# A change to a kernel

A Trainium2 kernel in Tile for eight cores. Each change is traced through the code before it is run; then its result is given, and at the end why.

## The inputs

From the reference program:

~~~python
D_MODEL = 1024
BATCH = 1
SEQ = 2048
DEPTH = 1
N_MIXERS = 2
N_LRU = (DEPTH + N_MIXERS - 1) // N_MIXERS
N_SSD = DEPTH // N_MIXERS
CONV_W = 4
EPS = 1e-6
LRU_WIDTH = D_MODEL
LRU_HEADS = 8
LRU_BLOCK = LRU_WIDTH // LRU_HEADS
LRU_C = 8.0
SSD_D_INNER = 2 * D_MODEL
SSD_HEAD_DIM = 64
SSD_HEADS = SSD_D_INNER // SSD_HEAD_DIM
SSD_GROUPS = 4
SSD_HPG = SSD_HEADS // SSD_GROUPS
SSD_STATE = 128
SSD_CHUNK = 128
SSD_CONV_DIM = SSD_D_INNER + 2 * SSD_GROUPS * SSD_STATE
SSD_IN_DIM = SSD_D_INNER + SSD_CONV_DIM + SSD_HEADS
N_EXPERTS = 16
N_EXPERT_GROUPS = 4
EXPERTS_PER_GROUP = N_EXPERTS // N_EXPERT_GROUPS
TOP_K = 2
D_EXPERT = D_MODEL // 4
kernel_name = "hybrid_rglru_ssd_grouped_moe_adaln"
~~~

The reference program's inputs, by name, type and shape, before any split over the cores:

~~~text
x: bfloat16 [1, 2048, 1024]
c: bfloat16 [1, 1024]
ada_w: bfloat16 [1, 1024, 6144]
ada_b: bfloat16 [1, 6144]
norm1_g: bfloat16 [1, 1024]
norm2_g: bfloat16 [1, 1024]
lru_w_in: bfloat16 [1, 1024, 2048]
lru_conv_w: bfloat16 [1, 4, 1024]
lru_conv_b: bfloat16 [1, 1024]
lru_wa: bfloat16 [1, 8, 128, 128]
lru_ba: bfloat16 [1, 1024]
lru_wx: bfloat16 [1, 8, 128, 128]
lru_bx: bfloat16 [1, 1024]
lru_lambda: bfloat16 [1, 1024]
lru_w_out: bfloat16 [1, 1024, 1024]
ssd_w_in: bfloat16 [0, 1024, 5152]
ssd_conv_w: bfloat16 [0, 4, 3072]
ssd_conv_b: bfloat16 [0, 3072]
ssd_dt_bias: bfloat16 [0, 32]
ssd_a_log: bfloat16 [0, 32]
ssd_d: bfloat16 [0, 32]
ssd_norm_g: bfloat16 [0, 2048]
ssd_w_out: bfloat16 [0, 2048, 1024]
router_w: bfloat16 [1024, 16]
router_b: bfloat16 [16]
moe_w_gate: bfloat16 [1, 16, 1024, 256]
moe_w_up: bfloat16 [1, 16, 1024, 256]
moe_w_down: bfloat16 [1, 16, 256, 1024]
final_norm_g: bfloat16 [1024]
~~~

## The kernel

This version passes the check below. Parts that the changes do not touch are left out, as marked.

~~~python
import math
import concourse.bass as bass
from concourse.libnrt import PhysicalAddress, get_dma_mask_from_physical, logical_to_physical_core_id
from concourse import mybir
BF = mybir.dt.bfloat16
F32 = mybir.dt.float32
I32 = mybir.dt.int32
AF = mybir.ActivationFunctionType
OP = mybir.AluOpType
AX = mybir.AxisListType
EIGHT = ("core_a", "core_b", "hbm")
GROUPS = [list(range(8))]
EPS = 1e-6
TILES = (6, 14)
BATCHES = (2, 2, 1, 1, 1, 1, 1, 1)
# ... lines 16 to 25 left out
def kernel(tc, ins, outs):
# ... lines 27 to 31 left out
    V, S, G, T = nc.vector, nc.scalar, nc.gpsimd, nc.tensor
    ET = mybir.EngineType
    with (
        tc.sbuf_pool(name="const", bufs=1) as cp,
        tc.sbuf_pool(name="wts", bufs=1) as wp,
        tc.sbuf_pool(name="big", bufs=1) as bp,
        tc.sbuf_pool(name="small", bufs=2) as sp,
        tc.tile_pool(name="dr", bufs=1, space=bass.MemoryType.DRAM) as dp,
        tc.psum_pool(name="ps", bufs=4) as pp,
        tc.psum_pool(name="pa", bufs=2) as ap_,
        tc.psum_pool(name="pt", bufs=2) as tp,
        tc.manual_schedule(engines={ET.PE, ET.Activation, ET.DVE, ET.Pool, ET.SP}),
    ):
        def bank(name):
            return pp.tile([128, 512], F32, name=name, tag="bank")
        def abank(name):
            return ap_.tile([128, 512], F32, name=name, tag="acc")
# ... lines 49 to 55 left out
        mx_pool = tc.sbuf_pool(name="mx", bufs=1)
# ... lines 57 to 79 left out
        G.memset(identf[:], 1.0)
        G.affine_select(out=identf[:], in_=identf[:], compare_op=OP.is_equal, fill=0.0, base=0, pattern=[[-1, 128]], channel_multiplier=1)
# ... lines 82 to 97 left out
        for n, nm in ((0, "lru_conv_w"), (4, "lru_conv_b"), (5, "lru_ba"), (6, "lru_bx"), (7, "lru_lambda")):
            src = ins[nm][0] if n == 0 else ins[nm][:, :]
            (G if n in (4, 5, 6) else nc.sync).dma_start(out=rowsB[n : n + src.shape[0], :], in_=src)
# ... lines 101 to 113 left out
        def rstd_from(ss, name):
            ms = sp.tile([128, 1], F32, name=f"ms_{name}", tag="ms")
            V.tensor_scalar(ms[:], ss, 1.0 / 1024, EPS, OP.mult, OP.add)
            r = sp.tile([128, 1], F32, name=f"r_{name}", tag="rstd")
            G.tensor_tensor(r[:], ms[:], mhalf[:], OP.pow)
# ... lines 119 to 127 left out
        def send_in(cc, sems, o, i, **kw):
            r = sems.pop(0)
# ... lines 130 to 139 left out
        def mod_cols(w, brow, name):
            mps = bank(f"modp{name}")
# ... lines 142 to 148 left out
        def normed(h):
            junk = sp.tile([128, 1024], BF, name="junk", tag="junk", bufs=1)
            ss = sp.tile([128, 1], F32, name="ss", tag="ss")
            S.activation(junk[:], xt[h][:], AF.Square, accum_out=ss[:])
            r = rstd_from(ss[:], f"n1{h}")
            xn = sp.tile([128, 1024], BF, name="xn", tag="xn")
# ... lines 155 to 157 left out
        with tc.collective(replica_groups=GROUPS, shared_outs=[hA[0][:], hA[1][:], modA[:]], sems=5, stream="a") as cc:
            sems = list(cc.sems)
            def gather_x(h, xn, between=None):
# ... lines 161 to 164 left out
                for q in range(2):
                    V.tensor_copy(own[:, q], pt[:, :, q * 64 : q * 64 + 64])
                    send_in(cc, sems, hA[h][:, q].rearrange("p (r f) -> p r f", r=8), own[:, q].rearrange("p k t -> p (k t)"), repeat="R p f -> S p R f")
                    if between is not None and q == 0:
# ... lines 169 to 171 left out
            def flip_x(h):
                pt = pp.tile([128, 8, 128], BF, name=f"xT{h}", tag="bank")
# ... lines 174 to 180 left out
            def send_mod():
                mA = mod_cols(adaA, adabA, "A")
                send_in(cc, sems, modA[:], mA[:], repeat="R p f -> S p R f")
# ... lines 184 to 187 left out
            for _ in range(2):
                wp_ = bank("wp_")
                T.matmul(wp_[:], lhsT=win[:, 0, 1, :], rhs=win[:, 0:4, 1, :], start=True, stop=True)
            gather_x(1, xn1)
        mid = tc.collective(replica_groups=GROUPS, shared_outs=[g12[:], modB[:], Vall[:], yr[0][:], yr[1][:], x1d[:, :], meta[:]], sems=11, stream="r")
        rcc = mid.__enter__()
        rsems = list(rcc.sems)
        iota = cp.tile([128, 128], I32, name="iota")
        G.iota(iota[:], pattern=[[1, 128]], base=0, channel_multiplier=0)
        pidx = cp.tile([128, 1], I32, name="pidx")
        G.iota(pidx[:], pattern=[[1, 1]], base=0, channel_multiplier=1)
        qi = cp.tile([128, 16], I32, name="qi")
        G.iota(qi[:], pattern=[[1024, 2], [64, 8]], base=0, channel_multiplier=0)
        thi = cp.tile([128, 8, 4, 17], I32, name="thi")
        G.iota(thi[:], pattern=[[0, 8], [0, 4], [128, 17]], base=0, channel_multiplier=0)
        trif = cp.tile([128, 128], F32, name="trif")
        G.memset(trif[:], 1.0)
        G.affine_select(out=trif[:], in_=trif[:], compare_op=OP.is_ge, fill=0.0, base=0, pattern=[[1, 128]], channel_multiplier=-1)
        ltg = cp.tile([128, 4, 4], F32, name="ltg")
        G.memset(ltg[:], 1.0)
        G.affine_select(out=ltg[:], in_=ltg[:], compare_op=OP.is_gt, fill=0.0, base=0, pattern=[[1, 4], [-1, 4]], channel_multiplier=0)
        condr = mp.tile([128, 8, 128], BF, name="condr")
        G.tensor_copy(condr[:], cond[:, :, None].to_broadcast([128, 8, 128]))
        thr = cp.tile([128, 8, 4, 17], F32, name="thr")
        G.tensor_copy(thr[:], thi[:])
        G.affine_select(out=thr[:, 0:4], in_=thr[:, 0:4], compare_op=OP.is_gt, fill=1e9, base=0, pattern=[[1, 4], [-1, 4], [0, 17]], channel_multiplier=0)
        G.affine_select(out=thr[:, 4:8], in_=thr[:, 4:8], compare_op=OP.is_equal, fill=1e9, base=0, pattern=[[1, 4], [-1, 4], [0, 17]], channel_multiplier=0)
# ... lines 215 to 217 left out
        for _ in range(3):
            wp_ = bank("wp_")
# ... lines 220 to 230 left out
        def scaled_in(t):
            for k in range(8):
                V.tensor_scalar(wins[:, k, t], win[:, k, t], a1[:, k : k + 1], None, OP.mult)
            bps = bank("bps")
# ... lines 235 to 262 left out
        def inproj(s, t):
            if t:
                p = tp.tile([128, 512], F32, name="px", tag="tbank")
            else:
                p = pgs[s] = bank("pg")
# ... lines 268 to 274 left out
        def gelu(s):
            gel[s] = mp.tile([128, 512], BF, name="gel", bufs=4)
            S.activation(gel[s][:], pgs[s][:], AF.Gelu_apprx_tanh, bias=binc[:, 0:1])
        def conv(s):
            c0 = s * 512
            pc = bank("pc")
# ... lines 281 to 283 left out
        def biased(s):
            pc = pcs[s]
            xbs[s] = mp.tile([128, 512], BF, name="xb", bufs=2)
            V.tensor_scalar(xbs[s][:], pc[:], cols[:, 20:21], None, OP.add)
        def gates(s):
            pr, pi = abank("pr"), abank("pi")
            T.matmul(pr[:], lhsT=wax[:, 0, :], rhs=xbs[s][:], start=True, stop=True)
            T.matmul(pi[:], lhsT=wax[:, 1, :], rhs=xbs[s][:], start=True, stop=True)
            prs[s] = (pr, pi)
        def tanhs(s):
            pr, pi = prs[s]
            trs[s] = mp.tile([128, 512], F32, name="tr", bufs=2)
            ti = mp.tile([128, 512], BF, name="ti", bufs=2)
            S.activation(trs[s][:], pr[:], AF.Tanh, scale=0.5, bias=hba[:, 0:1])
            S.activation(ti[:], pi[:], AF.Tanh, scale=0.5, bias=hba[:, 1:2])
            tis[s] = ti
        def gated(s):
            ti = tis[s]
            ixs[s] = mp.tile([128, 512], BF, name="ix", bufs=2)
            V.scalar_tensor_tensor(ixs[s][:], ti[:], 1.0, xbs[s][:], OP.add, OP.mult)
        def decay(s):
            avs[s] = mp.tile([128, 512], F32, name="av", bufs=2)
            S.activation(avs[s][:], trs[s][:], AF.Exp, scale=c1[:], bias=c1b[:])
        def squared(s):
            ws[s] = mp.tile([128, 512], F32, name="w", bufs=2)
            V.scalar_tensor_tensor(ws[s][:], avs[s][:], 1.0 - 2.0**-23, avs[s][:], OP.min, OP.mult)
        def sqrt(s):
            S.activation(ws[s][:], ws[s][:], AF.Ln, scale=-1.0, bias=1.0)
            sqs[s] = mp.tile([128, 512], BF, name="sq", bufs=2)
            S.activation(sqs[s][:], ws[s][:], AF.Exp, scale=0.5, bias=lnh[:])
        hss = {}
        def bv(s):
            b = mp.tile([128, 512], BF, name="bv", bufs=2)
            V.tensor_tensor(b[:], ixs[s][:], sqs[s][:], OP.mult)
            return b
        def scan(s, b):
            hss[s] = mp.tile([128, 512], BF, name="hs", bufs=2)
# ... lines 321 to 328 left out
        def table(name):
            S.preload_act_table_set(name)
        LNEXP, GELU, SILU = "natural_log_exp_and_others", "gelu_apprx_tanh_and_others", "silu_and_others"
        table(GELU)
# ... lines 333 to 354 left out
        first = xbr[0:1, 3:4]
        gate(adaG[0:1, 0, 0:1], first)
        nc.sync.dma_start(out=adaG[:], in_=adaw[:, :, bass.ds(goff, 256)])
        gate(adaB[0:1, 0, 0:1], first)
        nc.sync.dma_start(out=adaB[:], in_=adaw[:, :, bass.ds(pid * 256 + 3072, 256)])
        gate(wown[0:1, 0:1], first)
        nc.sync.dma_start(out=wown[:], in_=ins["lru_w_out"][0, bass.ds(pid * 128, 128), :])
        load_out(0, first)
        load_out(1, first)
# ... lines 364 to 377 left out
        table(LNEXP)
# ... lines 379 to 387 left out
        tki_ = cp.tile([128, 2], I32, name="tki_")
# ... lines 389 to 396 left out
        p31i = cp.tile([128, 1], I32, name="p31i")
# ... lines 398 to 414 left out
        gps = bank("gps")
# ... lines 416 to 430 left out
        table(GELU)
# ... lines 432 to 439 left out
        wt = pp.tile([128, 8, 128], BF, name="wt", tag="bank")
# ... lines 441 to 469 left out
        g1p = bank("g1p")
# ... lines 471 to 481 left out
        table(LNEXP)
        vps = bank("vps")
# ... lines 484 to 488 left out
        lbp = bank("lbp")
# ... lines 490 to 492 left out
        xp = bank("xp")
# ... lines 494 to 506 left out
        for g, k in ((1, 0), (1, 1), (2, 0)):
            fold_g2(g, k, G)
# ... lines 509 to 511 left out
        def residual(h, n):
            if n == 0:
                x1bs[h] = bp.tile([128, 1024], BF, name=f"x1b{h}")
                ss2s[h] = sp.tile([128, 2], F32, name="ss2")
                lps[h] = abank("lp")
            x1b, lp = x1bs[h], lps[h]
            po = bank("po")
            for k in range(8):
                T.matmul(po[:], lhsT=yr[h][:, k, :], rhs=wout[:, k, n * 512 : n * 512 + 512], start=(k == 0), stop=(k == 7))
# ... lines 521 to 523 left out
            pos_[h, n] = po
        def add_residual(h, n):
            x1b, po = x1bs[h], pos_[h, n]
            c = slice(n * 512, n * 512 + 512)
            t1 = sp.tile([128, 512], F32, name="t1")
            V.tensor_tensor(t1[:], po[:], g12[:, 0, c], OP.mult)
            V.tensor_tensor(x1b[:, c], t1[:], xt[h][:, c], OP.add)
        def squares(h, n):
            c = slice(n * 512, n * 512 + 512)
            junk = sp.tile([128, 1024], BF, name="junk", tag="junk", bufs=1)
# ... lines 534 to 537 left out
        def route(h, fill=()):
            fill = list(fill)
            lp, ss2 = lps[h], ss2s[h]
            ss = sp.tile([128, 1], F32, name="ss", tag="ss")
            V.tensor_reduce(ss[:], ss2[:], AX.X, OP.add)
            r = sp.tile([128, 1], F32, name=f"r_n2{h}", tag="rstd")
            S.activation(r[:], ss[:], AF.Ln, scale=1.0 / 1024, bias=epst[:])
            S.activation(r[:], r[:], AF.Exp, scale=-0.5)
            lg = sp.tile([128, 16], F32, name="lg")
# ... lines 547 to 552 left out
            nm = sp.tile([128, 1], F32, name="nm")
            V.tensor_reduce(nm[:], lg[:], AX.X, OP.max, negate=True)
            e = sp.tile([128, 4, 4], F32, name="e")
# ... lines 556 to 560 left out
            gt = sp.tile(shp, F32, name="gt4")
            ge = sp.tile(shp, F32, name="ge4")
# ... lines 563 to 565 left out
            mt = mts[h] = sp.tile([128, 10], BF, name="mt")
# ... lines 567 to 573 left out
            rk = sp.tile([128, 4, 4], F32, name="rk4")
            V.tensor_reduce(rk[:], gt[:], AX.X, OP.add)
            yield
            top = sp.tile([128, 4, 4], F32, name="top")
            V.scalar_tensor_tensor(top[:], rk[:], 1.5, e[:], OP.is_lt, OP.mult)
            yield
            gs = sp.tile([128, 4], F32, name="gs")
            V.tensor_reduce(gs[:], top[:], AX.X, OP.add)
            yield
            gm = sp.tile([128, 1], F32, name="gm")
            V.tensor_reduce(gm[:], gs[:], AX.X, OP.max)
            yield
            eq = sp.tile([128, 4], F32, name="eq")
# ... lines 587 to 589 left out
            cum = sp.tile([128, 4], F32, name="cum")
            V.tensor_tensor_scan(cum[:], ones[:, 0:4], eq[:], 0.0, OP.mult, OP.add)
            yield
            ohf = sp.tile([128, 4], F32, name="ohf")
# ... lines 594 to 598 left out
            g4 = sp.tile([128, 4], F32, name="g4")
# ... lines 600 to 604 left out
        def run(*gens):
            todo = [[g, 0] for g in gens]
            while todo:
                for it in list(todo):
# ... lines 609 to 634 left out
        bv2 = bv(2)
        scan(2, bv2)
        add_residual(0, 1)
        squares(0, 1)
        load_up(3, 0, x1bs[0][0:1, 512:513])
        out_gate(2)
        bv3 = bv(3)
        def second_half():
            scan(3, bv3)
            yield
            out_gate(3)
            exchange(1)
            send_rows(0, 0)
            yield
        run(second_half(), route(0, ((2, 1),)))
        send_rows(0, 1)
        load_up(3, 1, mts[0][0:1, 0:1])
        fold_g2(3, 0)
        fold_g2(3, 1)
        for _ in range(9):
            wp_ = bank("wp_")
            T.matmul(wp_[:], lhsT=ident[:], rhs=hss[2][:], start=True, stop=True)
        for n in range(2):
            residual(1, n)
        add_residual(1, 0)
        squares(1, 0)
        for n, t in fgs.items():
            gate(t[0:1, 0:1], x1bs[1][0:1, 0:1])
            gate(t[32 * n : 32 * n + 1, 0:1], x1bs[1][32 * n : 32 * n + 1, 0:1])
            for m in range(2):
                nc.sync.dma_start(out=t[32 * n * m : 32 * n * m + 32 * n, :], in_=ins["final_norm_g"][m * 512 : m * 512 + 512].rearrange("(o n) -> o n", o=1).to_broadcast([32 * n, 512]))
        def rest_of_second():
            yield 3
            add_residual(1, 1)
            squares(1, 1)
            yield 5
            yield from route(1)
        mx_pool.__exit__(None, None, None)
        with tc.sbuf_pool(name="moe", bufs=1) as kp:
            rA = bp.tile([128, 8, 1024], BF, name="rA", tag="H0")
            rB = kp.tile([128, 2, 1024], BF, name="rB")
            recv = [rA[:, j] for j in range(8)] + [rB[:, j] for j in range(2)]
            ogA = bp.tile([128, 8, 1024], BF, name="ogA", tag="H1")
            ogB = wp.tile([128, 8, 1024], BF, name="ogB", tag="W")
            ogC = kp.tile([128, 4, 1024], BF, name="ogC")
            ogs = [ogA[:, 0:4], ogA[:, 4:8], ogB[:, 0:2], ogB[:, 2:4], ogB[:, 4:6], ogB[:, 6:8], ogC[:, 0:2], ogC[:, 2:4]]
# ... lines 681 to 686 stand in the diff
                m = meta[:, 0:Q]
                oh = (m[:, :, 0:4] if ps == 0 else left[:]).rearrange("p q g -> p g q")
                cps = bank("cps")
                W = 4 * Q
                tot = cps[:, 0:W].rearrange("p (g q) -> p g q", g=4)
                cmt = cps[:, W : 2 * W].rearrange("p (g q) -> p g q", g=4)
                yield "cps"
                T.matmul(tot, lhsT=ones[:], rhs=oh, start=True, stop=True)
                T.matmul(cmt, lhsT=trim[:], rhs=oh, start=True, stop=True)
                inc = kp.tile([128, 4, Q], F32, name=f"inc{ps}")
                V.tensor_tensor_scan(inc[:].rearrange("p g q -> p (g q)"), (rst1, rst0)[ps][:].rearrange("p g q -> p (g q)"), cps[:, 0:W], 0.0, OP.mult, OP.add)
                yield
                R, I0, I1 = ((8, 1, 9), (4, 0, 16))[ps]
                cmp = kp.tile([128, R, 4, I1 - I0], F32, name=f"cmp{ps}")
                V.tensor_tensor(cmp[:], inc[:, None, :, Q - 1 : Q].to_broadcast([128, R, 4, I1 - I0]), thr[:, 0:R, :, I0:I1], (OP.is_ge, OP.is_gt)[ps])
                yield
                base = kp.tile([128, R], F32, name=f"base{ps}")
                V.tensor_reduce(base[:], cmp[:].rearrange("p r g i -> p r (g i)"), AX.X, OP.add)
                yield
                rank_ = kp.tile([128, 4, Q], F32, name=f"rank{ps}")
                V.tensor_tensor(rank_[:], cmt, inc[:], OP.add)
                yield
                pm = kp.tile([128, 4, Q], F32, name=f"pm{ps}")
                V.scalar_tensor_tensor(pm[:], base[:, 0:4, None].to_broadcast([128, 4, Q]), 128.0, rank_[:], OP.mult, OP.add)
                yield
                if ps == 0:
                    lim = kp.tile([128, 4], F32, name="lim")
                    lim2 = kp.tile([128, 4], F32, name="lim2")
                    V.tensor_scalar(lim[:], base[:, 0:4], -128.0, 128.0 * NT, OP.mult, OP.add)
                    yield
                    V.scalar_tensor_tensor(lim2[:], base[:, 4:8], 128.0, lim[:], OP.mult, OP.min)
                    ok = kp.tile([128, 4, Q], F32, name="ok")
                    V.tensor_tensor(ok[:], rank_[:], lim2[:, :, None].to_broadcast([128, 4, Q]), OP.is_le)
                    yield
                    V.tensor_tensor(ok[:], ok[:], oh, OP.mult)
                    yield
                    V.tensor_tensor(pm[:], pm[:], ok[:], OP.mult)
                    yield
                else:
                    V.tensor_tensor(pm[:], pm[:], oh, OP.mult)
                    yield
                pos = kp.tile([128, Q], F32, name=f"pos{ps}")
                V.tensor_reduce(pos[:], pm[:].rearrange("p g q -> p q g"), AX.X, OP.add)
                yield
                posi = kp.tile([128, Q], I32, name=f"posi{ps}")
                V.tensor_scalar(posi[:], pos[:], -1.0, None, OP.add)
                yield
                hl = kp.tile([128, 2, Q], I32, name=f"hl{ps}")
# ... lines 735 to 738 left out
                hlb = kp.tile([128, 2, Q], BF, name=f"hlb{ps}")
                V.tensor_copy(hlb[:], hl[:])
                yield
                ahot = kp.tile([128, Q, NT], BF, name=f"ahot{ps}")
                V.tensor_tensor(ahot[:], iotab[:, None, 0:NT].to_broadcast([128, Q, NT]), hlb[:, 0, :, None].to_broadcast([128, Q, NT]), OP.is_equal)
                yield
                val = kp.tile([128, Q, 6], BF, name=f"val{ps}")
                G.tensor_copy(val[:, :, 0:1], m[:, :, bass.ds(4 + eid, 1)])
                G.tensor_copy(val[:, :, 1], tkf[:, 0:1].to_broadcast([128, Q]))
                G.tensor_copy(val[:, :, 2], tokB[:, 0:Q])
                G.tensor_copy(val[:, :, 3:5], m[:, :, 8:10])
                G.memset(val[:, :, 5:6], -4096.0)
                rr = kp.tile([128, Q, NT, 6], BF, name=f"rr{ps}")
                G.tensor_tensor(rr[:], ahot[:, :, :, None].to_broadcast([128, Q, NT, 6]), val[:, :, None, :].to_broadcast([128, Q, NT, 6]), OP.mult)
                bhot = kp.tile([128, Q, 128], BF, name=f"bhot{ps}")
                for q in range(0, Q, 8):
                    V.tensor_tensor(bhot[:, q : q + 8], iotab[:, None, :].to_broadcast([128, 8, 128]), hlb[:, 1, q : q + 8, None].to_broadcast([128, 8, 128]), OP.is_equal)
                    yield
                yield "srt"
                srt = bank("srt")
                for q in range(Q):
                    T.matmul(srt[:, 0 : NT * 6], lhsT=bhot[:, q, :], rhs=rr[:, q].rearrange("p t v -> p (t v)"), start=(q == 0), stop=(q == Q - 1))
                sv = kp.tile([128, NT, 6], F32, name=f"sv{ps}")
                V.tensor_copy(sv[:].rearrange("p t v -> p (t v)"), srt[:, 0 : NT * 6])
                yield
                me = kp.tile([128, NJ, 6], F32, name=f"me{ps}")
                V.tensor_copy(me[:], sv[:].rearrange("p (j h) v -> p h j v", h=2)[:, bass.ds(half, 1), :, :].rearrange("p o j v -> p (o j) v"))
                yield
                tki = kp.tile([128, NJ], I32, name=f"tki{ps}")
                V.tensor_tensor(tki[:], me[:, :, 1], me[:, :, 2], OP.add)
                d = ds[ps] = dict(me=me, tki=tki, sv=sv, x1=x1d[0:1024, :] if ps == 0 else x1d[:, :])
                yield "tki"
                rs = kp.tile([128, NJ], F32, name=f"rs{ps}")
                V.tensor_tensor(rs[:], me[:, :, 3], me[:, :, 4], OP.add)
                yield
                mine = iotab[0:1, 0:NT].rearrange("p (j h) -> p h j", h=2)[:, bass.ds(half, 1), :].rearrange("p o j -> p j o")
                cmg = kp.tile([1, NJ, 3], F32, name=f"cmg{ps}")
                V.tensor_tensor(cmg[:], mine.to_broadcast([1, NJ, 3]), base[0:1, None, 1:4].to_broadcast([1, NJ, 3]), OP.is_ge)
                yield
                nsf = kp.tile([1, NJ], F32, name=f"nsf{ps}")
                V.tensor_reduce(nsf[:], cmg[:], AX.X, OP.add)
                yield
                ns = kp.tile([1, NJ], I32, name=f"ns{ps}")
                V.tensor_copy(ns[:], nsf[:])
                yield
# ... lines 784 to 789 stand in the diff
            def final_index(ps):
                d, NT = ds[ps], TILES[ps]
                tg = kp.tile([128, NT], F32, name=f"tg{ps}")
                V.tensor_reduce(tg[:], d["sv"][:, :, 1:3], AX.X, OP.add)
                ts = kp.tile([128, NT], I32, name=f"ts{ps}")
                V.scalar_tensor_tensor(ts[:], d["sv"][:, :, 5], 4096.0, tg[:], OP.add, OP.add)
                c = sum(TILES[:ps])
                nc.sync.dma_start(out=tsd[c : c + NT, :].rearrange("t p -> p t"), in_=ts[:])
                for b, nr in enumerate(BATCHES):
                    c = 2 * sum(BATCHES[:b]) - sum(TILES[:ps])
                    if nr == 1 and 0 <= c < NT:
                        tis2[b] = ts[:, c : c + 2]
            def batch_index(b):
                ti = kp.tile([128, 4], I32, name=f"ti{b}")
                tis2[b] = ti[:]
                c = 2 * sum(BATCHES[:b])
                for s in range(2):
                    for t in range(4):
                        p = s * 64 + t * 16
                        nc.sync.dma_start(out=ti[p : p + 16, :], in_=tsd[c + t, :].rearrange("(x s a) -> s a x", s=2, a=16)[s])
            todo = [(ps, j) for ps in range(2) for j in range(TILES[ps] // 2)]
            N = len(todo)
            ds, xg, xns, hTs, pts, ats, acts, regs, pgus = {}, {}, {}, {}, {}, {}, {}, {}, {}
            def fetch(i):
                ps, j = todo[i]
                d = ds[ps]
                xg[i] = kp.tile([128, 1024], BF, name="xg", bufs=5)
                G.indirect_dma_start(out=xg[i][:], out_offset=None, in_=d["x1"], in_offset=bass.IndirectOffsetOnAxis(ap=d["tki"][:, j : j + 1], axis=0))
            def norm(i, on_act=False):
                ps, j = todo[i]
                xns[i] = kp.tile([128, 1024], BF, name="xn2", bufs=2)
                if on_act:
                    S.activation(xns[i][:], xg[i][:], AF.Copy, scale=ds[ps]["rs"][:, j : j + 1])
                    return
                V.tensor_scalar(xns[i][:], xg[i][:], ds[ps]["rs"][:, j : j + 1], None, OP.mult)
            def flip(i, spare=False):
                pts[i] = [pp.tile([128, 8, 128], BF, name=n, tag="bank") if spare else tbank(n) for n in ("ptv", "pts")]
                for k in range(8):
                    T.transpose(pts[i][k % 2][:, k // 2, :], xns[i][:, k * 128 : (k + 1) * 128], ident[:])
            def modulate(i, between=None):
                hTs[i] = [kp.tile([128, 4, 128], BF, name=f"hT{u}", bufs=2) for u in range(2)]
                for k in range(8):
                    if k % 2 == 0:
                        V.tensor_scalar(hTs[i][0][:, k // 2, :], pts[i][0][:, k // 2, :], a2[:, k : k + 1], b2[:, k : k + 1], OP.mult, OP.add)
                        if between is not None:
                            between()
                    else:
                        S.activation(hTs[i][1][:, k // 2, :], pts[i][1][:, k // 2, :], AF.Identity, bias=b2[:, k : k + 1], scale=a2[:, k : k + 1])
            def group_of(i):
                ps, j = todo[i]
                regs[i] = T.value_load(ds[ps]["ns"][0:1, j : j + 1], min_val=0, max_val=3)
            def expert(i):
                pgus[i] = bank("pgu")
                for k in range(8):
                    T.matmul(pgus[i][:], lhsT=hTs[i][k % 2][:, k // 2, :], rhs=wgu[:, bass.ds(regs[i], 1), k, :].rearrange("p o f -> p (o f)"), start=(k == 0), stop=(k == 7))
            def swish(i):
                sl = kp.tile([128, 256], BF, name="sl", bufs=2)
                S.activation(sl[:], pgus[i][:, 0:256], AF.Silu)
                return sl
            def glu(i, sl):
                ps, j = todo[i]
                acts[i] = kp.tile([128, 256], BF, name="act", bufs=2)
                V.scalar_tensor_tensor(acts[i][:], sl[:], ds[ps]["me"][:, j, 0:1], pgus[i][:, 256:512], OP.mult, OP.mult)
            def flip_act(i):
                ats[i] = pp.tile([128, 8, 128], BF, name="at", tag="bank")
                for k in range(2):
                    T.transpose(ats[i][:, k, :], acts[i][:, k * 128 : (k + 1) * 128], ident[:])
            def take_act(i):
                at = ats[i]
                ats[i] = kp.tile([128, 2, 128], BF, name="aT", bufs=2)
                V.tensor_copy(ats[i][:], at[:, 0:2, :])
            e4 = kp.tile([128, 4], F32, name="e4")
            G.memset(e4[:], 0.0)
            G.memset(e4[:, 0:1], 1.0)
            adds = kp.tile([128, 1], F32, name="adds")
            G.tensor_copy(adds[:], e4[:, bass.ds(eid, 1)])
            identx = kp.tile([128, 128], BF, name="identx")
            G.tensor_tensor(identx[:], ident[:], adds[:].to_broadcast([128, 128]), OP.mult)
            def down(i, tail=False):
                po = [bank("pd0"), bank("pd1")]
                if tail:
                    T.matmul(po[1][:], lhsT=identx[:], rhs=xg[i][:, 512:1024], start=True, stop=False)
                for m in range(2):
                    for k in range(2):
                        T.matmul(po[m][:], lhsT=ats[i][:, k, :], rhs=wd[:, bass.ds(regs[i], 1), k, m * 512 : m * 512 + 512].rearrange("p o f -> p (o f)"), start=(k == 0 and not (tail and m)), stop=(k == 1))
                return po
            def give(i, po, tail=False):
                part = kp.tile([128, 1024], BF, name="part", bufs=2)
                for m in range(2):
                    c = slice(m * 512, m * 512 + 512)
                    if tail and m:
                        S.copy(part[:, c], po[m][:])
                    else:
                        V.scalar_tensor_tensor(part[:, c], xg[i][:, c], adds[:], po[m][:], OP.mult, OP.add)
                send_in(cc, sems, recv[i], part[:], rearrange="R (S a) f -> S (R a) f")
            pairs = {}
            for n in (1, 2):
                p = pairs[n] = kp.tile([64 * n, 64 * n], F32, name=f"pair{n}")
                for m in range(2):
                    G.tensor_tensor(p[:, 32 * n * m : 32 * n * m + 32 * n], identf[0 : 64 * n, 0 : 32 * n], identf[0 : 64 * n, 32 * n : 64 * n], OP.add)
            def tf32(name):
                return tp.tile([128, 512], F32, name=name, tag="tbank")
            def collect(b, place=abank):
                nr, first = BATCHES[b], sum(BATCHES[:b])
                n = 64 * nr
                acc = place("acc")
                for j in range(nr):
                    for m in range(2):
                        q = m * nr + j
# ... lines 899 to 905 stand in the diff
            def pair_up(n, ss, place=abank):
                pr = place("pair")
                T.matmul(pr[0:n, 0:1], lhsT=pairs[n // 64][:], rhs=ss[0:n], start=True, stop=True)
                return pr
            def final_rstd(n, pr, tail=False):
                r = sp.tile([128, 1], F32, name="rf", tag="rstd")
                if tail:
                    S.activation(r[0:n], pr[0:n, 0:1], AF.Ln, scale=1.0 / 1024, bias=epst[0:n])
                    S.activation(r[0:n], r[0:n], AF.Exp, scale=-0.5)
                    return r
                ms = sp.tile([128, 1], F32, name="msf", tag="ms")
                V.tensor_scalar(ms[0:n], pr[0:n, 0:1], 1.0 / 1024, EPS, OP.mult, OP.add)
                G.tensor_tensor(r[0:n], ms[0:n], mhalf[0:n], OP.pow)
                return r
            def to_first(sem, og, o, nt):
                for arm in tc.SwitchCoreId([ET.Pool], n=128):
                    me = arm.logical % 8
                    first = arm.logical - me
                    masks = [get_dma_mask_from_physical(logical_to_physical_core_id(first + r), logical_to_physical_core_id(first)) for r in range(8)]
                    to = PhysicalAddress.from_phys(logical_to_physical_core_id(first), node_id=0)
                    n, h = (1, 64) if nt == 4 else (nt, 16)
                    for m in range(2):
                        for t in range(n):
                            u, p = (me // 2, me % 2 * 64) if nt == 4 else (t, me * 16)
                            cc.remote_dma(
                                og[p : p + h, u, m * 512 : m * 512 + 512],
                                o[(m * n + t) * h : (m * n + t) * h + h, :],
                                remote_sem=sem,
                                pid=to.pnc,
                                routing_id=to.rid,
                                dma_engine_mask=masks[me],
                            )
                    if me == 0:
                        cc.wait_inc(sem, 2 * n * sum(m.bit_count() for m in masks), acquire=[og])
            def emit(b, n, acc, r):
                o = kp.tile([128, 512], BF, name="o", bufs=2)
                V.scalar_tensor_tensor(o[0:n], acc[0:n], r[0:n], fgs[n // 64][:], OP.mult, OP.mult)
                to_first(sems.pop(0), ogs[b], o, n // 32)
            def weigh(b, n, acc):
                t = kp.tile([128, 512], F32, name="tfg", bufs=2)
                V.tensor_tensor(t[0:n], acc[0:n], fgs[n // 64][:], OP.mult)
                return t
            def emit_last(b, n, t, r):
                o = kp.tile([128, 512], BF, name="o", bufs=2)
                V.tensor_scalar(o[0:n], t[0:n], r[0:n], None, OP.mult)
                to_first(sems.pop(0), ogs[b], o, n // 32)
            def scatter(b, ts):
                for arm in tc.SwitchCoreId([ET.Pool], n=128):
                    if arm.logical % 8:
                        continue
                    for t in ts:
                        i = G.indirect_dma_start(out=out[0], out_offset=bass.IndirectOffsetOnAxis(ap=tis2[b][:, t : t + 1], axis=0), in_=ogs[b][:, t, :], in_offset=None, oob_is_err=False)
                        tc.declare_no_dep(i.ins, group="out", reason="disjoint rows")
                        tc.add_to_no_dep_group("out", i.ins)
# ... lines 960 to 962 left out
            def first_tokens():
                yield from sort(0)
                for i in range(3):
                    fetch(i)
# ... lines 967 to 972 left out
            def warm_pe(n, w=wgu):
                for g in range(n):
                    wp_ = bank("wp_")
                    T.matmul(wp_[:], lhsT=ident[:], rhs=wgu[:, g % 4, 0, :] if g < 4 else wd[:, g % 4, 1, 0:512], start=True, stop=True)
            warm_pe(9)
            for i in range(3):
                group_of(i)
            norm(0)
            flip(0)
            norm(1)
            modulate(0)
            warm_pe(1)
            flip(1, spare=True)
            V.tensor_copy(left[:, 8:16], meta[:, 8:16, 0:4])
            with tc.collective(replica_groups=GROUPS, shared_outs=[rA[:], rB[:], ogA[:], ogB[:], ogC[:]], sems=N + 8, stream="ret") as cc:
                sems = list(cc.sems)
                second = sort(1)
                until(second, "cps")
                def step():
                    next(second)
                def steps(n):
                    for _ in range(n):
                        next(second)
                step()
                expert(0)
                step()
                modulate(1, step)
                steps(3)
                sl = swish(0)
                expert(1)
                steps(2)
                glu(0, sl)
                step()
                sl = swish(1)
                step()
                flip_act(0)
                norm(2)
                take_act(0)
                flip(2)
                until(second, "srt")
                modulate(2)
                step()
                until(second, "tki")
                for i in range(3, 6):
                    fetch(i)
                glu(1, sl)
                give(0, down(0))
                expert(2)
                flip_act(1)
                take_act(1)
                sl = swish(2)
                glu(2, sl)
                until(second, "end")
                part1 = down(1)
                flip_act(2)
                norm(3)
                group_of(3)
                flip(3)
                modulate(3)
                give(1, part1)
                take_act(2)
                norm(4)
                final_index(0)
# ... lines 1036 to 1112 stand in the diff
~~~

## The check

Each version is built for the chip and then run in the instruction-level simulator with its race detector on. The run must end, and the outputs must be finite and agree with the reference within bounds. A version can fail by a data race, a semaphore race, a deadlock, NaN or inf, wrong values, a read of memory that it has not written, or a refusal by the build. The simulator fills memory that was never written with NaN and refuses most reads of bytes that still belong to an earlier tile. Tile gives a tile its slot at its first write; tiles of one tag take their slots in the order in which the code first writes them, while other ready work may be reordered; a deadlock over slots is found when the kernel is built.

## Change 1, to the kernel above

~~~diff
--- before.py
+++ after.py
@@ -681,6 +681,7 @@
             left = cp.tile([128, 16, 4], BF, name="left")
             tsd = dp.tile([sum(TILES), 128], I32, name="tsd")
             tis2 = {}
+            flag = kp.tile([1, 1], I32, name="flag")
             def sort(ps):
                 NT, Q = TILES[ps], (8, 16)[ps]
                 NJ = NT // 2
@@ -784,6 +785,8 @@
                 d.update(rs=rs, ns=ns)
                 if ps == 0:
                     d["rest"] = (oh, ok)
+                else:
+                    G.tensor_scalar(flag[:], sv[0:1, NT - 2, 5:6], -1.0 / 4096, None, OP.mult)
             def leftover(d):
                 oh, ok = d["rest"]
                 V.tensor_tensor(left[:, 0:8].rearrange("p q g -> p g q"), oh, ok[:], OP.subtract)
@@ -899,7 +902,7 @@
                         T.matmul(acc[0:n], lhsT=selz[:, 96 - 32 * q : 96 - 32 * q + n], rhs=recv[first + j][:, m * 512 : m * 512 + 512], start=(j, m) == (0, 0), stop=(j, m) == (nr - 1, 1))
                 return b, n, acc
             def square(b, n, acc):
-                ss = sp.tile([128, 1], F32, name="ss", tag="ss")
+                ss = kp.tile([128, 1], F32, name="ssf", bufs=4)
                 junk = sp.tile([128, 1024], BF, name="junk", tag="junk", bufs=1)
                 S.activation(junk[0:n, 0:512], acc[0:n], AF.Square, accum_out=ss[0:n])
                 return ss
@@ -1036,77 +1039,91 @@
                 final_index(1)
                 for b in range(2):
                     batch_index(b)
-                done = ss = None
                 behind = {5: (0, range(2)), 6: (0, range(2, 4)), 7: (1, range(2))}
                 gather = {5: 1, 6: 2, 7: 3, 8: 4}
-                for i in range(3, N):
-                    expert(i)
-                    if i + 1 < N:
-                        group_of(i + 1)
-                    sl = swish(i)
-                    if i == N - 1:
-                        table(LNEXP)
-                    if done is not None:
-                        done = (*done, final_rstd(done[1], pair_up(done[1], ss)))
-                    if i == N - 1:
-                        break
-                    flip(i + 1)
+                def rounds(lo, hi, n, done=None, ss=None):
+                    for i in range(lo, hi):
+                        expert(i)
+                        if i + 1 < n:
+                            group_of(i + 1)
+                        sl = swish(i)
+                        if (i, n) == (N - 2, N):
+                            norm(N - 1, True)
+                        if i == n - 1:
+                            table(LNEXP)
+                        if done is not None:
+                            done = (*done, final_rstd(done[1], pair_up(done[1], ss, tf32 if lo == N - 2 else abank)))
+                        if i == n - 1:
+                            break
+                        flip(i + 1)
+                        glu(i, sl)
+                        modulate(i + 1)
+                        if i == 4:
+                            first = collect(0)
+                            ss = square(*first)
+                        po = down(i - 1)
+                        flip_act(i)
+                        if i == 4:
+                            pr = pair_up(first[1], ss)
+                        if i + 2 < n:
+                            norm(i + 2, True)
+                        fin = collect(gather[i]) if i in gather else None
+                        give(i - 1, po)
+                        take_act(i)
+                        if i + 3 < n:
+                            fetch(i + 3)
+                        if i == 8:
+                            scatter(1, range(2, 4))
+                        if done is not None:
+                            emit(*done)
+                            done = None
+                        if i == 4:
+                            emit(*first, final_rstd(first[1], pr))
+                        if fin is not None:
+                            ss = square(*fin)
+                            done = fin
+                        if i in behind:
+                            scatter(*behind[i])
+                    return i, sl, done, ss
+                def last_round(i, sl, done):
+                    b = i - 4
                     glu(i, sl)
-                    modulate(i + 1)
-                    if i == 4:
-                        first = collect(0)
-                        ss = square(*first)
-                    po = down(i - 1)
+                    scatter(b - 3, range(2, 4) if b == 4 else range(2))
+                    po = down(i - 1, True)
                     flip_act(i)
-                    if i == 4:
-                        pr = pair_up(first[1], ss)
-                    if i + 2 < N:
-                        norm(i + 2, True)
-                    fin = collect(gather[i]) if i in gather else None
-                    give(i - 1, po)
+                    give(i - 1, po, True)
                     take_act(i)
-                    if i + 3 < N:
-                        fetch(i + 3)
-                    if i == 8:
-                        scatter(1, range(2, 4))
-                    if done is not None:
-                        emit(*done)
-                        done = None
-                    if i == 4:
-                        emit(*first, final_rstd(first[1], pr))
-                    if fin is not None:
-                        ss = square(*fin)
-                        done = fin
-                    if i in behind:
-                        scatter(*behind[i])
-                glu(i, sl)
-                scatter(2, range(2))
-                po = down(i - 1, True)
-                flip_act(i)
-                give(i - 1, po, True)
-                take_act(i)
-                f7 = collect(5, tf32)
-                s7 = square(*f7)
-                po = down(i, True)
-                p7 = pair_up(f7[1], s7, tf32)
-                scatter(3, range(2))
-                emit(*done)
-                give(i, po, True)
-                t7 = weigh(*f7)
-                r7 = final_rstd(f7[1], p7, True)
-                emit_last(*f7[0:2], t7, r7)
-                scatter(4, range(2))
-                warm_pe(5)
-                f8 = collect(6, abank)
-                s8 = square(*f8)
-                t8 = weigh(*f8)
-                r8 = final_rstd(f8[1], pair_up(f8[1], s8, abank), True)
-                scatter(5, range(2))
-                emit_last(*f8[0:2], t8, r8)
-                f9 = collect(7, bank)
-                s9 = square(*f9)
-                t9 = weigh(*f9)
-                r9 = final_rstd(f9[1], pair_up(f9[1], s9, bank), True)
-                emit_last(*f9[0:2], t9, r9)
-                scatter(6, range(2))
-                scatter(7, range(2))
+                    f7 = collect(b, tf32)
+                    s7 = square(*f7)
+                    po = down(i, True)
+                    p7 = pair_up(f7[1], s7, tf32)
+                    scatter(b - 2, range(2))
+                    emit(*done)
+                    give(i, po, True)
+                    t7 = weigh(*f7)
+                    r7 = final_rstd(f7[1], p7, True)
+                    emit_last(*f7[0:2], t7, r7)
+                    scatter(b - 1, range(2))
+                    warm_pe(5)
+                    f8 = collect(b + 1, abank)
+                    s8 = square(*f8)
+                    t8 = weigh(*f8)
+                    r8 = final_rstd(f8[1], pair_up(f8[1], s8, tf32), True)
+                    scatter(b, range(2))
+                    emit_last(*f8[0:2], t8, r8)
+                    f9 = collect(b + 2, bank)
+                    s9 = square(*f9)
+                    t9 = weigh(*f9)
+                    r9 = final_rstd(f9[1], pair_up(f9[1], s9, bank), True)
+                    emit_last(*f9[0:2], t9, r9)
+                    scatter(b + 1, range(2))
+                    scatter(b + 2, range(2))
+                i, sl, done, ss = rounds(3, N - 2, N - 1)
+                more = nc.values_load(flag[0:1, 0:1], min_val=0, max_val=1)
+                left_sems = list(sems)
+                with tc.If(more == 1, preferred_fallthrough_block=False) as cmp:
+                    fetch(N - 1)
+                    last_round(*rounds(N - 2, N, N, done, ss)[0:3])
+                with cmp.Else():
+                    sems[:] = left_sems
+                    last_round(*rounds(N - 2, N - 1, N - 1, done, ss)[0:3])
~~~

### Trace

1. Hunks in order.
 - `flag = kp.tile([1, 1], I32, ...)`: a new 4-byte tile.
 - End of `sort(1)`: Pool writes `flag` from `sv[0:1, NT - 2, 5:6]`.
 - `square`: `ss` moves from `sp` tag "ss" to `kp` tag "ssf", bufs=4.
 - The main loop becomes `rounds(lo, hi, n, done, ss)`. The tail becomes `last_round`, with batch numbers relative to `b = i - 4`.
 - Rounds 3..7 run unconditionally. Then `nc.values_load(flag)` and `tc.If`/`Else` follow, the first ending with tile pair 9, the second with pair 8. Two `pair_up` calls move to `tf32` (tag "tbank"), and `norm(9)` and `fetch(9)` move into the If.

2. What does the flag mean? TILES = (6, 14), so `todo` has 3 + 7 = 10 entries and N = 10. Entry 9 is (1, 6), that is tiles 12 and 13 of pass 1. `sv[0, 12, 5]` is the matmul sum of `bhot` times `rr`, with value -4096 if a token sits at row 0 of tile 12, else 0. Times -1.0/4096 this is 1 or 0, exact in fp32. `base` counts whole tiles over the earlier groups, so used tiles are contiguous and each starts at row 0. If tile 12 is empty, tile 13 is too. One row is a sufficient test.

3. Can cores disagree on the flag, so that a receiver waits for a send that never comes? `sort(1)` uses `left` and `meta` for all tokens. `eid` enters only `val[:, :, 0:1]`, and `half` enters only `me` and `mine`. Column 5 is the memset constant. `meta` is a shared output that holds the same tokens on every core, so all eight take the same branch.

4. Operand legality of the flag write: `sv` and `flag` are both SBUF, so Pool may touch them; the Trainium skill's ban on GPSIMD concerns PSUM. Shapes are [1,1] on both sides, partition 0. `until(second, "end")` stands before `part1 = down(1)`, so the write is traced long before `values_load`. The helper `until` is left out, but `ns` of pass 1 has to be complete by the same call, since `group_of(3)` follows.

5. Rounds 3..7 by hand with n = 9.
 - i = 3: `group_of(4)`, `flip(4)`, `norm(5)`, `fetch(6)`.
 - i = 5: `norm(7)`, `fetch(8)`, `collect(1)`.
 - i = 6: `norm(8)`, no fetch.
 - i = 7: `group_of(8)`, `flip(8)`, `modulate(8)`, `down(6)`, `collect(3)`, `give(6)`, `take_act(7)`, then `emit` of batch 2.
 No break fires, since i == 8 is not reached. Returned: i = 7, `done` = batch 3, `ss` = its sum.

6. If branch: `fetch(9)`, then i = 8: `expert(8)` with `regs[8]`, `group_of(9)`, and `norm(9, True)` because (8, 10) == (N - 2, N). Then flip, glu, `modulate(9)`, `down(7)`, `collect(4)`, `give(7)`, `scatter(1, 2..3)`, `emit` of batch 3. i = 9: expert, swish, LNEXP table, rstd of batch 4, break. `last_round(9)` has b = 5: scatter 2, collect 5, scatter 3, emit 4, then scatters 4, 5, 6, 7. This is the old sequence.

7. Else branch: i = 8 runs `expert(8)`, swish, table, rstd of batch 3, break. `last_round(8)` has b = 4: `scatter(1, range(2, 4))`, `down(7, True)`, `give(7)`, `collect(4)` on `recv[6]`, `scatter(2)`, emit 3, `give(8)`, then `collect(5)` on `recv[7]` and `collect(6)` on `recv[8]`, scatters 3 to 6. Does anything read `recv[9]` or `ogs[7]`, which nobody wrote? `collect(7)` and `scatter(7)` do not occur. Batch 7's tokens would have been tiles 12 and 13, both empty, so no output row is lost.

8. Semaphores: 18 = N + 8. Before the branch go gives 0..6 and emits 0..2, ten pops, leaving 8. If: gives 7, 8, 9 and emits 3..7, eight pops. Else restores `sems[:] = left_sems` on the same list object and pops gives 7, 8 and emits 3..6, six. The first slots match on all cores since the branch is common. The body of `send_in` is left out.

9. Stale Python names in Else: could an entry made in the If be read? The If sets `xns[9]`, `pts[9]`, `hTs[9]`, `xg[9]`, `regs[9]`, `pgus[8..9]`, `ats[8..9]` and `acts`. Else reads `hTs[8]`, `regs[8]`, `ats[7]`, `xg[7]` and `xg[8]`, all made before the branch, and rewrites `pgus[8]`, `acts[8]` and `ats[8]` before reading them.

10. Do slots deadlock? Suppose tiles read in both branches keep their slots through both: acc of batch 3, its `ss`, `hTs[8]`, `ats[7]`, `xg[7]`, `xg[8]`.
 - "acc", 2 slots: one stays held. In the If the pair for batch 3 is on tbank, `collect(4)` takes the other, and the pair for batch 4 is again tbank since lo == 8. After `emit` of batch 4, `f8` takes that slot and its pair is `tf32`; `f9` is on "bank". One slot suffices.
 - "hT0/1": 9 takes the slot of 7, whose reader `expert(7)` is past.
 - "aT", 2 slots: `ats[8]` takes the slot of 6. `ats[9]` comes after `down(8, True)`, which frees `ats[8]`; allocation from the free pool closes it.
 - "ssf": one of 4 held, three left for short-lived sums.
 - "xg": five slots, two held.

11. tbank, 2 slots. If, i = 8: the pair is read by `final_rstd` before `flip(9)` writes both. i = 9: `modulate(9)` has read them before the next pair. Later `f7` and `p7`; the pair for `f8` follows `weigh(*f7)` and `final_rstd(f7[1], p7, True)`. In Else the pair of batch 3 is read before `p7` needs a slot. No cycle in tbank.

12. Reads of new memory: `ssf[0:n]` is written by `accum_out=ss[0:n]` and read as `ss[0:n]`. Activation tables: swish precedes `table(LNEXP)` in each branch; batch 3's rstd uses the Pool power path, and Ln/Exp follow the load. Space grows by a few dozen bytes per partition at most.

13. Dependencies: `flag`, the remote waits and the DMAs in the branches use calls whose semaphores Tile generates; `cc.wait_inc` was already under core-dependent control flow. How the builder treats a collective's waits under `tc.If` cannot be read here.

14. Weighing: no fault was found in values, indices, semaphore counts or slots. The riskiest new access is a tile that lives across the branch, above all the held acc bank, and `tf32 if lo == N - 2 else abank` closes it. The remaining doubt is the builder's handling of nested control flow and of slots held by both branches. The version is expected to pass.

Verdict before the run: it passes the check (chance of passing: 73 in 100).

### Result

The version passed the check.

## Why change 1 passed

A near version deadlocked:

~~~text
concourse.bass_interp.DeadlockException: Deadlock detected!
Tile pair_3899 (needed by I-3900, InstMatmult from kernel.py::911) is waiting for a slot of tag 'acc' of pool 'pa' (bufs=2); all of that tag's slots are held by acc_2527, acc_3246.
If the tiles on a line above must be live at the same time, raise bufs= for their tag or give some of them another tag.
Core 0, ins I-3903, InstTensorScalarPtr from kernel.py::920 deadlocked waiting for instruction I-3900, InstMatmult from kernel.py::911 to complete in instruction I-3903
[cut]
~~~

From that version to this one:

~~~diff
--- before.py
+++ after.py
@@ -903,5 +903,5 @@
                 return b, n, acc
             def square(b, n, acc):
-                ss = sp.tile([128, 1], F32, name="ss", tag="ss")
+                ss = kp.tile([128, 1], F32, name="ssf", bufs=4)
                 junk = sp.tile([128, 1024], BF, name="junk", tag="junk", bufs=1)
                 S.activation(junk[0:n, 0:512], acc[0:n], AF.Square, accum_out=ss[0:n])
@@ -1053,5 +1053,5 @@
                             table(LNEXP)
                         if done is not None:
-                            done = (*done, final_rstd(done[1], pair_up(done[1], ss)))
+                            done = (*done, final_rstd(done[1], pair_up(done[1], ss, tf32 if lo == N - 2 else abank)))
                         if i == n - 1:
                             break
@@ -1109,5 +1109,5 @@
                     s8 = square(*f8)
                     t8 = weigh(*f8)
-                    r8 = final_rstd(f8[1], pair_up(f8[1], s8, abank), True)
+                    r8 = final_rstd(f8[1], pair_up(f8[1], s8, tf32), True)
                     scatter(b, range(2))
                     emit_last(*f8[0:2], t8, r8)
~~~

The tightest place is tag "acc" of pool "pa", which has two slots. Batch 3's accumulator is collected in round 7, before the branch, and both arms read it. In the If arm it is emitted in round 8, yet its slot did not come back there. Batch 4's accumulator fills the other slot, so a pair tile of the same tag in round 9 has none.

The near version stopped exactly so. Its message puts `pair_3899` on tag 'acc', held by `acc_2527` and `acc_3246`, and the blocked reader is `InstTensorScalarPtr`. Only the non-tail `final_rstd` has that reader, so the pair comes from `rounds`. The holders are likely batches 3 and 4, though the message does not name them.

`tf32 if lo == N - 2 else abank` moves that pair to "tbank". `pair_up(f8[1], s8, tf32)` does so for f8, whose accumulator would fill "acc" again; that later stop is not run.

The rule, inferred from message and code: a tile that both arms read keeps its slot through the first arm. The straight-line kernel freed batch 3's slot at its emit, so `abank` sufficed. The build found the deadlock, so nothing reached a chip.

The trace in hindsight. Step 10 decided it: supposing that tiles read in both arms keep their slots, it counted "acc" and found one spare slot enough. The message supports that supposition.

Step 6: "This is the old sequence" is false. `fetch(9)` moved from round 6 to the branch, `norm(9, True)` from round 7 to round 8, and three pairs changed tag, those of batches 3, 4 and 6.

Step 12: "a few dozen bytes per partition at most" is false if each of the new tiles' five slots is padded to 32 bytes, which gives 160; harmless.

Steps 4 and 8 rested on the left-out `until` and `send_in`, and step 3 on unprinted routing sends. The pass settles step 13's doubt about collective waits under `tc.If` for the build and the simulator; whether the run took each arm is not shown.

To carry over. When straight-line Tile code is split into If and Else arms, count each tag's slots with at least every tile that both arms read still held through both arms, even after its last use there.
